# A change to a kernel

A Trainium2 kernel in raw Bass. Each change is traced through the code before it is run; then its result is given, and at the end why.

## The inputs

From the reference program:

~~~python
D_MODEL = 2048
BATCH = 1
SEQ = 512
DEPTH = 1
DEC_BATCH = 8
DEC_SEQ = 1
PAST_LEN = 2048
PAGE_SIZE = 128
MIX_DIM = D_MODEL
CONV_DIM = MIX_DIM // 4
CONV_W = 3
HG_DIM = MIX_DIM // 4
HG_HEADS = 4
HG_DK = HG_DIM // HG_HEADS
HG_CHUNK = 16
HEAD_DIM = 64
ATTN_DIM = MIX_DIM - CONV_DIM - HG_DIM
N_HEADS = ATTN_DIM // HEAD_DIM
N_KV_HEADS = N_HEADS // 4
Q_PER_KV = N_HEADS // N_KV_HEADS
KV_DIM = N_KV_HEADS * HEAD_DIM
WINDOW = 128
N_GROUPS = 4
EXPERTS_PER_GROUP = 4
N_EXPERTS = N_GROUPS * EXPERTS_PER_GROUP
TOP_K = 2
D_EXPERT = D_MODEL // 4
ALPHA = (2 * DEPTH) ** 0.25
BETA = (8 * DEPTH) ** -0.25
LN_EPS = 1e-5
RMS_EPS = 1e-6
SPLIT_SIZES = (CONV_DIM, CONV_DIM, CONV_DIM, HG_DIM, HG_DIM, HG_DIM, HG_DIM, ATTN_DIM, KV_DIM, KV_DIM)
IN_DIM = sum(SPLIT_SIZES)
kernel_name = "hymba_hybrid_conv_hgrn2_swa_hmoe_step"
F32 = jnp.float32
_drawn_inputs = setup_inputs
def setup_inputs(seed: int = 0) -> dict:
    key = jax.random.key(seed)
    ks = jax.random.split(key, 24)
    nrm = lambda k, shape, scale: jax.random.normal(k, shape, F32) * scale
    w_buf = min(WINDOW, PAST_LEN)
    return {
        "x_prompt": nrm(ks[0], (BATCH, SEQ, D_MODEL), 1.0),
        "x_sample": nrm(ks[1], (DEC_BATCH, DEC_SEQ, D_MODEL), 1.0),
        "state_conv": nrm(ks[2], (DEPTH, DEC_BATCH, CONV_W - 1, CONV_DIM), 1.0),
        "state_hgrn": nrm(ks[3], (DEPTH, DEC_BATCH, HG_HEADS, HG_DK, HG_DK), 0.5),
        "cache_k_win": nrm(ks[4], (DEPTH, DEC_BATCH, w_buf, N_KV_HEADS, HEAD_DIM), 1.0),
        "cache_v_win": nrm(ks[5], (DEPTH, DEC_BATCH, w_buf, N_KV_HEADS, HEAD_DIM), 1.0),
        "w_in": nrm(ks[6], (DEPTH, D_MODEL, IN_DIM), D_MODEL ** -0.5),
        "w_out": nrm(ks[7], (DEPTH, MIX_DIM, D_MODEL), BETA * MIX_DIM ** -0.5),
        "conv_w": nrm(ks[8], (DEPTH, CONV_W, CONV_DIM), CONV_W ** -0.5),
        "hg_lb_param": nrm(ks[9], (DEPTH, HG_DIM), 1.0),
        "hg_gain": 1.0 + nrm(ks[10], (DEPTH, HG_DK), 0.02),
        "attn_sinks": nrm(ks[11], (DEPTH, N_HEADS), 1.0),
        "ln1_g": 1.0 + nrm(ks[12], (DEPTH, D_MODEL), 0.02),
        "ln1_b": nrm(ks[13], (DEPTH, D_MODEL), 0.02),
        "w_group": nrm(ks[14], (DEPTH, D_MODEL, N_GROUPS), D_MODEL ** -0.5),
        "b_group": nrm(ks[15], (DEPTH, N_GROUPS), 0.01),
        "w_router": nrm(ks[16], (DEPTH, D_MODEL, N_EXPERTS), D_MODEL ** -0.5),
        "b_router": nrm(ks[17], (DEPTH, N_EXPERTS), 0.01),
        "w_gate": nrm(ks[18], (DEPTH, N_EXPERTS, D_MODEL, D_EXPERT), D_MODEL ** -0.5),
        "w_up": nrm(ks[19], (DEPTH, N_EXPERTS, D_MODEL, D_EXPERT), D_MODEL ** -0.5),
        "w_down": nrm(ks[20], (DEPTH, N_EXPERTS, D_EXPERT, D_MODEL), BETA * D_EXPERT ** -0.5),
        "ln2_g": 1.0 + nrm(ks[21], (DEPTH, D_MODEL), 0.02),
        "ln2_b": nrm(ks[22], (DEPTH, D_MODEL), 0.02),
    }
def setup_inputs(seed=0):
    import zlib
    import numpy as np
    out = dict(_drawn_inputs(seed))
    spreads = {}
    factors = {'hg_gain': 21.57,
     'b_group': 168.698,
     'b_router': 27.406,
     'ln2_g': 20.894,
     'ln2_b': 21.545,
     'attn_sinks': 9.04}
    for name, (base, spread) in spreads.items():
        noise = np.random.default_rng([zlib.crc32(name.encode()), seed]).standard_normal(out[name].shape)
        drawn = base * np.exp(spread * noise) if base else spread * noise
        out[name] = __import__('jax').numpy.asarray(drawn.astype(out[name].dtype))
    for name, factor in factors.items():
        out[name] = (out[name] * factor).astype(out[name].dtype)
    return out
~~~

## The kernel

This version passes the check below. Parts that the changes do not touch are left out, as marked.

~~~python
import math
from contextlib import ExitStack
import numpy as np
import concourse.bass as bass
from concourse import mybir
F32 = mybir.dt.float32
F32R = mybir.dt.float32r
F16 = mybir.dt.float16
I32 = mybir.dt.int32
ALU = mybir.AluOpType
ACT = mybir.ActivationFunctionType
AX = mybir.AxisListType
D = 2048
SEQ, DB = 512, 8
T = SEQ + DB
HALF = T // 2
NT, TT = 5, T // 5
KC = D // 128
NU = 40
# ... lines 20 to 33 left out
def feature_order():
    cc, ch, cb = 512, 1024, 0
    hq, hf, hi, hg = 1536, 2048, 2560, 3072
# ... lines 37 to 42 left out
    for h in range(4):
        out += [np.arange(b + 128 * h, b + 128 * h + 128) for b in (hq, hf, hi, hg)]
# ... lines 45 to 55 left out
NQ = 4 * NU
STEPS = [(l, qb) for l in range(2) for qb in range(4)]
def schedule():
    at = {q: [] for q in range(NQ + 40)}
    for t in range(2):
        b = (24, 56)[t]
        at[b].append(("att_setup", t))
        for i in range(8):
            at[b + 1 + 3 * i].append(("att_scores", 8 * t + i))
            at[b + 4 + 3 * i].append(("att_turn", 8 * t + i))
# ... lines 66 to 81 left out
def build(nc, a, o):
# ... lines 83 to 88 left out
    IDENT = sb("IDENT", [128, 128], F32, 0)
    ONES = sb("ONES", [128, 128], F32, 512)
    NDIST = sb("NDIST", [128, 256], F32, 1024)
    MASK = sb("MASK", [128, 8, 128], F16, 2048)
    NDS = sb("NDS", [64, 2, 128], F32, 4096)
    SM = sb("SM", [128, 512], F32, 5120)
    O_RING = 7168
    RAW = sb("RAW", [128, 2, 2048], F32, O_RING)
    HI = sb("HI", [128, 2, 2048], F32R, O_RING + 16384)
    LO = sb("LO", [128, 2, 2048], F32R, O_RING + 32768)
# ... lines 99 to 101 left out
    O_Y = O_XT + 66560
    Y = sb("Y", [128, KC, T], F32, O_Y)
    O_PR = O_Y + 33280
    PR = sb("PR", [128, 16, T], F32, O_PR)
    O_T = O_PR + 33280
# ... lines 107 to 109 left out
    KCA = sb("KCA", [128, DB, 128], F32, O_T + 10240)
    VCA = sb("VCA", [128, DB, 128], F32, O_T + 14336)
    SELF = sb("SELF", [DB, 2, 128], F32, O_T + 18432)
# ... lines 113 to 169 left out
    HIST = SM[:, 64:128].rearrange("p (j b r) -> p j b r", j=4, b=DB)
    MX = SM[:, 128:144].rearrange("p (k j) -> p k j", j=4)
    MXS = SM[:, 144:150]
    DEC = SM[:, 152:156]
    FS = [SM[:, 160:168], SM[:, 168:176]]
    ST = SM[:, 192:312].rearrange("p (i n s) -> p i n s", i=NT, n=4)
    MV = SM[:, 320:340].rearrange("p (i s) -> p i s", i=NT)
    with ExitStack() as ctx:
        def sem(name):
            return ctx.enter_context(nc.semaphore(name))
        s_const = sem("const_in")
        s_ones = sem("ones_set")
        s_x = [sem(f"x_in{g}") for g in range(8)]
        s_xh = sem("x_hi")
        s_xl = sem("x_lo")
# ... lines 185 to 190 stand in the diff
        s_grp = sem("group_done")
        s_act = sem("act_chain")
        s_dve = sem("dve_chain")
        s_vt_t = sem("v_turned")
        s_vt = sem("v_copied")
        s_sc = sem("scores_ready")
        s_mx = sem("max_ready")
        s_ex = sem("exp_ready")
        s_p = sem("probs_ready")
        s_tp = sem("probs_turned")
        s_pt = sem("probs_t_copied")
        s_pv = sem("pv_ready")
        s_yc = sem("pv_copied")
        s_kc = sem("cache_in")
        s_self = sem("self_rows_in")
        s_w_kv = sem("kv_states_out")
# ... lines 207 to 325 left out
        EBF = small("EBF", [TT, 32])
        EBI = small("EBI", [1, 32], I32)
        def used(eng, u):
            if u < NU:
                eng.wait_ge(s_acc, 2 * u + 2)
            else:
                eng.wait_ge(s_ob, 2 * (u - NU) + 2)
        block = ctx.enter_context(nc.Block())
        def acc(m):
            return BANK[:, m % 3, 0:HALF]
        MB = [BANK[:, 3 + k, :] for k in range(5)]
        def slot(u):
            return PR[:, u % 16, :]
        def passed(eng):
            eng.sem_inc(s_passed, 1)
        @block.sync
        def _(sp):
            def unit(u, w):
                if u >= 2:
# ... lines 345 to 356 stand in the diff
            vc = a["cache_v"].rearrange("b s n -> s b n")
# ... lines 358 to 378 stand in the diff
                    sp.wait_ge(h_o, h)
                sp.dma_start(S0[:, :, :], a["s0"][h]).then_inc(h_s0, 16)
            def hg3(h):
                sp.wait_ge(h_st, h + 1)
# ... lines 383 to 403 stand in the diff
            for k in range(2):
                unit(NU + k, a["w_out"][k])
            sp.wait_ge(s_grp, 10)
            sp.wait_ge(h_out, 128)
            sp.dma_start(o["cs"], CVO[:, :, :]).then_inc(c_out, 16)
            sp.wait_ge(c_out, 16)
            def residual(m):
                if m < NRT:
                    sp.wait_ge(s_yl, m + 1)
                else:
                    sp.wait_ge(s_log, (m - NRT) // 4 + 1)
                sp.dma_start(RT[:, m % NRT, :], a["xT"][:, T * m:T * m + T]).then_inc(s_r[m % NRT], 16)
            for m in range(4):
                residual(m)
            def bload(i, m0, w, j):
# ... lines 419 to 421 left out
                        sp.wait_ge(b_lo[(i - NRAW) % NHL], (i - NRAW) // NHL + 1)
                else:
                    sp.wait_ge(b_lo[(2 + i) % NHL], (2 + i) // NHL + 1 + 4 * (j - 1))
                    passed(sp)
                sp.dma_start(RAWB[:, s, :], w).then_inc(b_raw[s], 16)
            for n in range(KC):
                if n + 2 < KC:
                    unit(NU + n + 2, a["w_out"][n + 2])
                if n + 4 < KC:
                    residual(n + 4)
                if n == 0:
                    sp.wait_ge(s_yl, KC)
                    sp.dma_start(WR[:, :, :], a["wr"]).then_inc(s_wr, 16)
                    sp.dma_start(GB1[:, :, :], a["gb1"]).then_inc(s_wr, 16)
                    sp.dma_start(LG[:, :], a["ln1g"]).then_inc(s_lg, 16)
                    sp.dma_start(LB[:, :], a["ln1b"]).then_inc(s_lg, 16)
                    for t, s in ((TRI, "tri"), (IOS, "ios"), (THB, "thb"), (IO24, "io24"), (IO4, "io4"), (IO16, "io16"), (CUTS, "cuts"), (VAL, "val"), (LIM, "lim"), (RB, "rb")):
                        sp.dma_start(t[:], a[s]).then_inc(s_rc, 16)
            sp.wait_ge(s_lo, NU + 16)
            for i in range(NRAW):
                if i == 2:
                    sp.wait_ge(s_ob, 2 * KC)
                bload(i, None, (a["w_gate"], a["w_up"])[i % 2][0, :, 2048 * (i // 2):2048 * (i // 2) + 2048], 0)
            for i in range(NT):
                if i >= NT - NXD:
                    sp.wait_ge(s_x1d, i - NT + NXD + 1)
                else:
                    sp.wait_ge(s_x1, i + 1)
                sp.dma_start(x1_rows[i * TT:(i + 1) * TT, :], R[:, i, :]).then_inc(s_x1w, 16)
            sp.wait_ge(b_yw, 16)
            for i in range(NRAW, 8):
                bload(i, None, (a["w_gate"], a["w_up"])[i % 2][0, :, 2048 * (i // 2):2048 * (i // 2) + 2048], 0)
            sp.wait_ge(r_idx, 1)
            nb = sp.value_load(EBI[0:1, 31:32], min_val=8, max_val=MAXB - 1) + 1
            def gate_up(j, m0):
                e = sp.value_load(EBI[0:1, bass.ds(j, 1)], min_val=0, max_val=NE - 1)
                for i in range(8):
# ... lines 459 to 479 left out
            sp.wait_ge(b_xg, 16 * nb)
            passed(sp)
            sp.wait_ge(b_xl, 4 * nb + 4)
            passed(sp)
            sp.wait_ge(b_yw, 16 * nb + 16)
            passed(sp)
            for i in range(NT):
                for c, dst in ((0, YA), (1, YB)):
                    sp.dma_start(dst[:, i, :], y_rows[c * T + i * TT:c * T + (i + 1) * TT, :]).then_inc(f_in[i], 16)
            for i in (0, 1, 2, 4, 3):
                if i in (2, 3):
                    sp.wait_ge(f_y, i - 1)
                else:
                    sp.wait_ge(f_yd, 3 if i == 4 else i + 1)
                n = TT if i < NT - 1 else TT - DB
# ... lines 495 to 501 stand in the diff
        def _(pool):
            def lo(u):
# ... lines 504 to 513 stand in the diff
            pool.memset(XG[:, :], 0.0).then_inc(s_ones, 1)
            pool.wait_ge(s_lg, 32)
            for i in range(NT - NXD):
                pool.wait_ge(s_nrm, i + 1)
                pool.tensor_tensor(R[:, i, :], R[:, i, :], LG[:, :], ALU.mult).then_inc(s_x1g, 1)
                pool.wait_ge(s_x1g, i + 1)
                pool.tensor_tensor(R[:, i, :], R[:, i, :], LB[:, :], ALU.add).then_inc(s_x1, 1)
            pool.wait_ge(s_ones, 2)
            last_token, last_row = pool.to_reg(T - 1), pool.to_reg(2 * T - 1)
            def gather(j, landed):
                pool.tensor_copy(TIXC[:, :], TIX[:, bass.ds(j, 1)]).then_inc(b_ix, 1)
                pool.wait_ge(b_ix, j + 1)
                passed(pool)
                pool.indirect_dma_start(
                    out=XG[:, :], out_offset=None, in_=x1_rows,
                    in_offset=bass.IndirectOffsetOnAxis(ap=TIXC[:, 0:1], axis=0),
# ... lines 530 to 553 left out
            scatter(nb)
            pool.wait_ge(b_xg, 16 * nb)
            passed(pool)
            for i in range(2, NT):
                pool.wait_ge(f_in[i], 32)
                pool.tensor_tensor(YA[:, i, :], YA[:, i, :], YB[:, i, :], ALU.add).then_inc(f_ab, 1)
            pool.wait_ge(f_ln, 32)
            for i in (2, 3):
                pool.wait_ge(f_g, i + 1)
                pool.tensor_tensor(R[:, i, :], R[:, i, :], LB2[:, :], ALU.add).then_inc(f_y, 1)
        @block.scalar
        def _(act):
            chain = [0]
            def done(ins):
                chain[0] += 1
# ... lines 569 to 575 stand in the diff
            def copy_proj(m):
                u, hf = m // 2, m % 2
                act.wait_ge(s_acc, m + 1)
                if u >= 16 and hf == 0:
# ... lines 580 to 586 stand in the diff
                if u in HG0:
                    scale = DK ** -0.5
                act.activation(PR[:, u % 16, hf * HALF:(hf + 1) * HALF], acc(m), ACT.Copy, scale=scale).then_inc(s_pr, 1)
# ... lines 590 to 596 stand in the diff
            def att_scores(s):
                l, qb = STEPS[s % 8]
                k0 = 128 if qb == 0 else 0
                act.wait_ge(s_mx, s + 1)
                for j in range(4):
                    ins = act.activation(SC[:, j, k0:256], SC[:, j, k0:256], ACT.Exp, bias=MX[:, 1, j:j + 1],
                                         accum_out=MX[:, 3, j:j + 1])
                done(ins)
                act.activation(MX[:, 2, :], MX[:, 2, :], ACT.Exp).then_inc(s_ex, 1)
            def att_turn(s):
                l, qb = STEPS[s % 8]
                h0 = 1 if qb == 0 else 0
                act.wait_ge(s_tp, s + 1)
                if s >= 1:
                    act.wait_ge(s_pv, s)
                for k in range(h0, 2):
                    ins = act.activation(PT[:, k, :, :], MB[2 + k].rearrange("p (c n) -> p c n", c=4), ACT.Copy)
                ins.then_inc(s_pt, 1)
            def smp(s, t):
                if s == 0:
                    act.wait_ge(s_m[0], t + 1)
                    for k in range(2):
                        ins = act.activation(KTS[:, 4 * k:4 * k + 4, :], MB[2 + k].rearrange("p (c n) -> p c n", c=4), ACT.Copy)
                    ins.then_inc(s_m[1], 1)
                elif s == 1:
                    act.wait_ge(s_m[2], t + 1)
                    act.activation(SST[:, 0:32], MB[0][:, 0:32], ACT.Copy)
                    act.activation(SST[:, 32:64], MB[1][:, 0:32], ACT.Copy).then_inc(s_m[3], 1)
# ... lines 625 to 628 left out
                elif s == 3:
                    act.wait_ge(s_m[8], t + 1)
                    act.activation(PST[:, :], MB[3][:, 0:64], ACT.Copy).then_inc(s_m[9], 1)
# ... lines 632 to 655 left out
                act.activation(e[:, :, 0, :], runs(SF[:, :], n)[:, :, 0, :], ACT.Exp).then_inc(h_fac, 1)
            def hg_final(h):
                act.wait_ge(h_vt, h + 1)
                act.activation(VTK[:, :, :], MB[2].rearrange("p (c n) -> p c n", c=4), ACT.Copy).then_inc(h_vtc, 1)
                act.wait_ge(h_acc, 8 * h + 8)
                act.activation(EF[:, 0, 0:SEQ], PF[:, :], ACT.Exp)
                act.activation(EF[:, 1, 0:SEQ], SF[:, :], ACT.Exp).then_inc(h_fin, 1)
            def hg(s, h):
                if s == 1:
                    act.wait_ge(h_kt, h + 1)
                    act.activation(PF[:, :], MB[2], ACT.Copy).then_inc(h_ktc, 1)
                elif s == 3:
                    act.wait_ge(h_gc, h + 1)
                    act.activation(EF[:, 1, :], EF[:, 1, :], ACT.Exp, scale=-1.0).then_inc(h_ge, 1)
                elif s == 5:
# ... lines 671 to 678 stand in the diff
                if q % 2 == 0 and q >= 2:
                    copy_proj(q // 2 - 1)
                if q % 4 == 0 and q // 4 + 1 < NU:
                    hi(q // 4 + 1)
                for what, n in MIX[q]:
                    if what == "att_setup":
                        att_setup(n)
                    elif what == "att_scores":
                        att_scores(n)
                    elif what == "att_turn":
                        att_turn(n)
                    elif what.startswith("smp"):
                        smp(int(what[3:]), n)
                    elif what == "hg_prep":
                        hg_prep(n)
                    elif what == "hg_factor":
                        hg_factor(n)
                    elif what == "hg_final":
                        hg_final(n)
                    elif what in ("hg1", "hg3", "hg5"):
                        hg(int(what[2:]), n)
            hi(NU)
            copy_proj(2 * NU - 1)
            act.wait_ge(s_acc, 2 * NU)
            for c in range(KC):
                if c in (8, 12):
                    act.wait_ge(s_grp, 8 if c == 8 else 10)
                act.activation(XH[:, c, :], Y[:, c, :], ACT.Copy).then_inc(s_yh, 1)
            act.wait_ge(h_out, 128)
            def residual_copies(k):
                act.wait_ge(s_turn, 4 * k + 4)
                for i in range(NT):
                    act.activation(R[:, i, 512 * k:512 * k + 512], BANK[0:TT, 2 + i, :], ACT.Copy).then_inc(s_rcp, 1)
            for n in range(KC):
                if n + 1 < KC:
                    hi(NU + n + 1)
# ... lines 715 to 731 left out
            def bhi(i, m0, j):
# ... lines 733 to 740 left out
                act.activation(HIB[:, s, :], RAWB[:, r, :], ACT.Copy).then_inc(b_hi, 1)
# ... lines 742 to 748 left out
            def token_hi(g, j):
                act.wait_ge(b_tx, 4 * j + g + 1)
                act.activation(XGH[:, 4 * g:4 * g + 4, :], BANK[:, 2 + g % 2, :].rearrange("p (c n) -> p c n", c=4), ACT.Copy).then_inc(b_xh, 1)
            def h_hi(j):
                act.wait_ge(b_th, j + 1)
                act.activation(HTH[:, :, :], BANK[:, 6, :].rearrange("p (c n) -> p c n", c=4), ACT.Copy).then_inc(b_hh, 1)
            def out_copy(n, i, j):
                act.wait_ge(b_used, 12 * j - 3 + i)
                act.activation(YO[:, 512 * n:512 * n + 512], BANK[:, 4 + n % 2, :], ACT.Copy).then_inc(b_y, 1)
# ... lines 758 to 790 left out
            bhi(3, 0, nb)
            for n in range(1, 4):
                out_copy(n, n, nb)
            for i in range(NT):
                act.wait_ge(f_st, i + 1)
                done(act.activation(YA[:, i, :], R[:, i, :], ACT.Square, bias=MV[0:TT, i, 0:1], accum_out=MV[0:TT, i, 1:2]))
                act.activation(MV[0:TT, i, 2:3], MV[0:TT, i, 1:2], ACT.Sqrt, bias=EPS_LN[0:TT, :], scale=1.0 / D).then_inc(f_sd, 1)
                act.wait_ge(f_rs, i + 1)
                act.activation(R[:, i, :], R[:, i, :], ACT.Identity, scale=MV[0:TT, i, 2:3], bias=MV[0:TT, i, 3:4]).then_inc(f_nm, 1)
        @block.vector
        def _(dve):
            chain = [0]
            def done(ins):
                chain[0] += 1
                ins.then_inc(s_dve, 1)
# ... lines 806 to 812 stand in the diff
            done(dve.tensor_tensor(LBT, LBP, LBP, ALU.subtract))
            done(dve.tensor_scalar(LBT, LBT, 1.0, None, ALU.add))
            done(dve.reciprocal(OML, LBT))
            done(dve.tensor_tensor(LBT, LBT, OML, ALU.mult))
            done(dve.tensor_tensor(LB0, LBT, LBT, ALU.subtract))
            done(dve.tensor_scalar(OML, LB0, -1.0, 1.0, ALU.mult, ALU.add))
            def att_scores(s):
                t, (l, qb) = s // 8, STEPS[s % 8]
                k0 = 128 if qb == 0 else 0
                dve.wait_ge(s_sc, s + 1)
                if s >= 1:
                    dve.wait_ge(s_tp, s)
                for j in range(4):
                    h = 8 * t + 4 * l + j
                    src = MB[j // 2].rearrange("p (c n) -> p c n", c=2)[:, j % 2, k0:256]
                    ins = dve.scalar_tensor_tensor(SC[:, j, k0:256], NDIST[:, k0:256], SLOPE[h], src, ALU.mult, ALU.add)
# ... lines 829 to 833 left out
                dve.tensor_tensor(MX[:, 2, :], sk, MX[:, 0, :], ALU.subtract).then_inc(s_mx, 1)
# ... lines 835 to 840 left out
            def att_pv(s):
# ... lines 842 to 844 left out
                dve.tensor_copy(Y[b:b + 64, 4 * t:4 * t + 4, 128 * qb:128 * qb + 128],
                                MB[4][b:b + 64, :].rearrange("p (c n) -> p c n", c=4)).then_inc(s_yc, 1)
            def smp(s, t):
                if s == 2:
                    dve.wait_ge(s_m[4], t + 1)
                    done(dve.tensor_tensor(SSR[:, :], MB[1][0:64, 0:128], NDS[:, t, :], ALU.add))
                    done(dve.tensor_reduce(MXS[0:64, 0:1], SSR[:, :], AX.X, ALU.max))
                    sk = SINKC[0:64, t:t + 1]
                    done(dve.tensor_tensor(MXS[0:64, 0:1], MXS[0:64, 0:1], sk, ALU.max))
                    dve.tensor_scalar(MXS[0:64, 1:2], MXS[0:64, 0:1], -1.0, None, ALU.mult)
                    dve.tensor_tensor(MXS[0:64, 2:3], sk, MXS[0:64, 0:1], ALU.subtract).then_inc(s_m[5], 1)
                    dve.wait_ge(s_m[6], t + 1)
                    done(dve.tensor_tensor(MXS[0:64, 3:4], MXS[0:64, 3:4], MXS[0:64, 2:3], ALU.add))
                    done(dve.reciprocal(MXS[0:64, 3:4], MXS[0:64, 3:4]))
                    dve.tensor_scalar(SSR[:, :], SSR[:, :], MXS[0:64, 3:4], None, ALU.mult).then_inc(s_m[7], 1)
                elif s == 4:
                    dve.wait_ge(s_m[10], t + 1)
                    dve.tensor_copy(Y[:, 4 * t:4 * t + 4, SEQ:T],
                                    MB[4][:, 0:32].rearrange("p (b g) -> p g b", b=DB)).then_inc(s_grp, 1)
            def hg_prep(h):
                q0 = HG0[h]
# ... lines 866 to 872 stand in the diff
                done(dve.reciprocal(f, f))
                done(dve.tensor_scalar(f, f, OML[:, h:h + 1], LB0[:, h:h + 1], ALU.mult, ALU.add))
                dve.tensor_copy(FS[h % 2], f[:, SEQ:T]).then_inc(h_f, 1)
            def hg_k(h):
                f = slot(HG0[h] + 1)
                if h:
                    dve.wait_ge(h_out, 32 * h)
                done(dve.memset(SF[:, :], 0.0))
                dve.wait_ge(h_g, h + 1)
                dve.tensor_scalar(f, f, -1.0, 1.0, ALU.mult, ALU.add).then_inc(h_k, 1)
            def runs(tile, n):
                return tile.rearrange("p (b s n) -> p b s n", s=2, n=n)
            def hg_factor(x):
                h, l = x // 8, x % 8
                q, k = slot(HG0[h]), slot(HG0[h] + 1)
# ... lines 888 to 902 left out
            def hg_level(x):
                h, l = x // 8, x % 8
                dve.wait_ge(h_lev, 8 * h + l + 1)
                if l == 0:
                    m = MASK[:, l:l + 1, :].to_broadcast([128, 4, 128])
                    dve.tensor_tensor(AT[:, :, :], MB[0].rearrange("p (c n) -> p c n", c=4), m, ALU.mult).then_inc(h_acc, 1)
                else:
                    n = 1 << (l - 1)
                    m = runs(MASK[:, l, :], n)[:, :, 1, :].unsqueeze(1).to_broadcast([128, 4, 64 // n, n])
# ... lines 912 to 915 left out
            def hg(s, h):
# ... lines 917 to 955 left out
                elif s == 5:
# ... lines 957 to 959 left out
                    dve.tensor_tensor(Y[:, 8 + h, :], TMP[:, :], g, ALU.mult).then_inc(s_grp, 1)
            def conv(j):
                cc, ch, cb = (slot(CV0[j] + k) for k in range(3))
                dve.wait_ge(s_pr, 2 * CV0[j] + 6)
                y = Y[:, 12 + j, :]
# ... lines 965 to 976 left out
            for q in range(NQ):
                for what, n in MIX[q]:
                    if what == "att_scores":
                        att_scores(n)
                    elif what == "att_pv":
                        att_pv(n)
                    elif what.startswith("smp"):
                        smp(int(what[3:]), n)
                    elif what == "hg_prep":
                        hg_prep(n)
                    elif what == "hg_k":
                        hg_k(n)
                    elif what == "hg_factor":
                        hg_factor(n)
                    elif what == "hg_level":
                        hg_level(n)
                    elif what in ("hg0", "hg1", "hg2", "hg3", "hg4", "hg5"):
                        hg(int(what[2:]), n)
                    elif what == "conv":
                        conv(n)
            for c in range(KC):
# ... lines 998 to 1000 left out
                dve.tensor_tensor(XL[:, c, :], Y[:, c, :], XH[:, c, :].bitcast(F32), ALU.subtract).then_inc(s_yl, 1)
# ... lines 1002 to 1035 left out
            done(tt(LO_G[:, :, :], LO_G[:, :, :], T20[:, :, :], ALU.subtract))
# ... lines 1037 to 1044 left out
            tt(G4[1][:, :, :], gl, bc(col(GM), TT, NT, 4), ALU.subtract).then_inc(r_e, 1)
# ... lines 1046 to 1052 left out
            done(ts(G4[2][:, :, :], G4[0][:, :, :], 0.5, -NEG, ALU.subtract, ALU.mult))
# ... lines 1054 to 1063 left out
            tt(DIF[:, :], V2[:, :], V1[:, :], ALU.subtract).then_inc(r_e, 1)
# ... lines 1065 to 1081 left out
            tt(ONE[:, :, :], GE[:, :, 0:MAXB + 1], GE[:, :, 1:MAXB + 2], ALU.subtract)
# ... lines 1083 to 1112 left out
            def blo(i, m0, j):
                s, r = (i % NHL, i % NRAW) if m0 is None else ((2 + i) % NHL, (2 + i) % NRAW)
                dve.wait_ge(b_hi, i + 1 if m0 is None else 12 * j + i - 3)
                dve.tensor_tensor(LOB[:, s, :], RAWB[:, r, :], HIB[:, s, :].bitcast(F32), ALU.subtract).then_inc(b_lo[s], 1)
# ... lines 1117 to 1121 left out
            def token_lo(g, j):
                dve.wait_ge(b_xh, 4 * j + g + 1)
                dve.tensor_tensor(XGL[:, 4 * g:4 * g + 4, :], BANK[:, 2 + g % 2, :].rearrange("p (c n) -> p c n", c=4),
                                  XGH[:, 4 * g:4 * g + 4, :].bitcast(F32), ALU.subtract).then_inc(b_xl, 1)
            def h_lo(j):
                dve.wait_ge(b_hh, j + 1)
                dve.tensor_tensor(HTL[:, :, :], BANK[:, 6, :].rearrange("p (c n) -> p c n", c=4), HTH[:, :, :].bitcast(F32),
                                  ALU.subtract).then_inc(b_hl, 1)
# ... lines 1130 to 1192 left out
            rstd(3)
            gained(2)
            gained(3)
            rstd(4)
            gained(4)
            shifted(4)
        @block.tensor
        def _(pe):
            def products(bank, hw, lw, hf, c, ready):
                cols = slice(hf * HALF, (hf + 1) * HALF)
                pe.matmul(bank, hw[:, c, :], XH[:, c, cols], start=(c == 0), stop=False)
                pe.matmul(bank, hw[:, c, :], XL[:, c, cols], start=False, stop=False)
                ins = pe.matmul(bank, lw[:, c, :], XH[:, c, cols], start=False, stop=(c == KC - 1))
                if c == KC - 1:
                    ins.then_inc(ready, 1)
# ... lines 1208 to 1216 stand in the diff
                    for hf in range(2):
                        products(acc(hf), hw, lw, hf, c, s_acc)
            def quarter(u, hf, kq):
                m = 2 * u + hf
                if hf == 0 and kq == 0:
                    pe.wait_ge(s_hi, u + 1)
                    pe.wait_ge(s_lo, u + 1)
                if kq == 0 and m >= 3:
                    pe.wait_ge(s_pr, m - 2)
                hw = HI[:, u % 2, :].rearrange("p (c n) -> p c n", c=KC)
                lw = LO[:, u % 2, :].rearrange("p (c n) -> p c n", c=KC)
                for c in range(8 * kq, 8 * kq + 8):
                    products(acc(m), hw, lw, hf, c, s_acc)
            def att_setup(t):
                u0 = ATT0[t]
                pe.wait_ge(s_pr, 2 * u0 + 12)
                pe.wait_ge(s_const, 160)
                if t:
                    pe.wait_ge(s_grp, t)
                for c in range(4):
                    ins = pe.transpose(MB[2][:, 128 * c:128 * c + 128], slot(u0 + 1)[:, 128 * c:128 * c + 128], IDENT[:, :])
                ins.then_inc(s_vt_t, 1)
                for k in range(2):
                    ins = pe.transpose(MB[3][0:DB, 128 * k:128 * k + 128], slot(u0 + k)[:, SEQ:T], IDENT[:, :])
                ins.then_inc(s_vt_t, 1)
            def att_scores(s):
# ... lines 1243 to 1247 left out
                for j in range(4):
                    dst = MB[j // 2].rearrange("p (c n) -> p c n", c=2)[:, j % 2, k0:256]
                    ins = pe.matmul(dst, slot(u0 + 2 + j)[b:b + 64, 128 * qb:128 * qb + 128],
                                    slot(u0)[b:b + 64, 128 * qb - 128 + k0:128 * qb + 128], start=True, stop=True)
                ins.then_inc(s_sc, 1)
            def att_turn(s):
# ... lines 1254 to 1258 left out
                for k in range(1 if qb == 0 else 0, 2):
                    for j in range(4):
                        ins = pe.transpose(MB[2 + k][:, 128 * j:128 * j + 128], SC[:, j, 128 * k:128 * k + 128], IDENT[:, :])
                ins.then_inc(s_tp, 1)
            def att_pv(s):
# ... lines 1264 to 1268 left out
                ks = [1] if qb == 0 else [0, 1]
                for k in ks:
                    ins = pe.matmul(MB[4][b:b + 64, :], VT[:, qb - 1 + k, b:b + 64], PT[:, k, :, :],
                                    start=(k == ks[0]), stop=(k == 1))
                ins.then_inc(s_pv, 1)
            def smp(s, t):
                u0 = ATT0[t]
                if s == 0:
                    pe.wait_ge(s_kc, 32 * (t + 1))
                    pe.wait_ge(s_self, 32 * (t + 1))
                    pe.wait_ge(s_pt, 8 * t + 8)
                    for b in range(DB):
                        ins = pe.transpose(MB[2 + b // 4][:, 128 * (b % 4):128 * (b % 4) + 128], KCA[:, b, :], IDENT[:, :])
# ... lines 1282 to 1291 left out
                elif s == 2:
                    pe.wait_ge(s_m[3], t + 1)
                    pe.transpose(MB[1][0:64, 0:128], SST[:, :], IDENT[:, :]).then_inc(s_m[4], 1)
                elif s == 3:
                    pe.wait_ge(s_m[7], t + 1)
                    pe.transpose(MB[3][:, 0:64], SSR[:, :], IDENT[0:64, 0:64]).then_inc(s_m[8], 1)
                elif s == 4:
                    pe.wait_ge(s_m[9], t + 1)
                    pe.wait_ge(s_yc, 8 * t + 8)
                    for b in range(DB):
                        for l in range(2):
                            c = 32 * l + 4 * b
                            ins = pe.matmul(MB[4][64 * l:64 * l + 64, 4 * b:4 * b + 4], VCA[:, b, 64 * l:64 * l + 64],
                                            PST[:, c:c + 4], start=True, stop=True)
                    ins.then_inc(s_m[10], 1)
            def hg_level(x):
# ... lines 1308 to 1316 left out
                for c in range(4):
                    cols = slice(128 * c, 128 * c + 128)
                    if l == 0:
                        ins = pe.matmul(MB[0][:, cols], k[:, cols], q[:, cols], start=True, stop=True)
                    else:
                        n = 1 << (l - 1)
                        qq = QF[:, z, cols].rearrange("p (b s n) -> p b s n", s=2, n=n)[:, :, 1, :]
                        ins = pe.matmul(MB[l % 2][:, 64 * c:64 * c + 64], QF[:, z, cols], qq, start=True, stop=True)
                ins.then_inc(h_lev, 1)
                if l == 4:
                    v = slot(HG0[h] + 2)
                    for c in range(4):
                        ins = pe.transpose(MB[2][:, 128 * c:128 * c + 128], v[:, 128 * c:128 * c + 128], IDENT[:, :])
                    ins.then_inc(h_vt, 1)
            def spread(h, c):
# ... lines 1332 to 1334 left out
                for b in range(4):
                    t = SEQ + 4 * c + b
                    ins = pe.transpose(MB[4][:, 128 * b:128 * b + 128], v[:, t:t + 1].to_broadcast([128, 128]), IDENT[:, :])
                ins.then_inc(h_vb, 1)
            def hg(s, h):
# ... lines 1340 to 1342 left out
                elif s == 1:
                    pe.wait_ge(h_ks, h + 1)
                    pe.wait_ge(h_vtc, h + 1)
                    for c in range(4):
                        ins = pe.transpose(MB[2][:, 128 * c:128 * c + 128], EF[:, 1, 128 * c:128 * c + 128], IDENT[:, :])
# ... lines 1348 to 1354 left out
                elif s == 4:
# ... lines 1356 to 1358 left out
                    for c in range(4):
                        cols = slice(128 * c, 128 * c + 128)
                        pe.matmul(MB[0][:, cols], VTK[:, c, :], AT[:, c, :], start=True, stop=(c == 0))
                        if c:
                            pe.matmul(MB[0][:, cols], SF[:, 128 * c - 128:128 * c], QF[:, 0, cols], start=False, stop=True)
# ... lines 1364 to 1371 left out
            for q in range(NQ):
# ... lines 1373 to 1376 left out
                for what, n in MIX[q]:
                    if what == "att_setup":
                        att_setup(n)
                    elif what == "att_scores":
                        att_scores(n)
                    elif what == "att_turn":
                        att_turn(n)
                    elif what == "att_pv":
                        att_pv(n)
                    elif what.startswith("smp"):
                        smp(int(what[3:]), n)
                    elif what == "hg_level":
                        hg_level(n)
                    elif what in ("hg0", "hg1", "hg2", "hg4", "hg5"):
                        hg(int(what[2:]), n)
            def turn(n):
# ... lines 1393 to 1396 left out
                    pe.wait_ge(s_rcp, NT * (n // 4))
                for i in range(NT):
                    ins = pe.transpose(BANK[0:TT, 2 + i, 128 * (n % 4):128 * (n % 4) + 128], RT[:, n % NRT, i * TT:(i + 1) * TT], IDENT[:, :])
                ins.then_inc(s_turn, 1)
            def router(k):
                if k == 0:
                    pe.wait_ge(s_gw, 1)
                    for j, w in ((400, GW), (420, WR)):
                        for c in range(KC):
                            pe.matmul(BANK[0:TT, 7, j:j + 20], ONES[:, 0:TT], w[:, c, :], start=(c == 0), stop=(c == KC - 1))
                for i in range(NT):
                    for c in range(4):
                        ins = pe.matmul(BANK[0:TT, 7, 100 * k + 20 * i:100 * k + 20 * i + 20], RT[:, (4 * k + c) % NRT, i * TT:(i + 1) * TT],
                                        GW[:, 4 * k + c, :], start=(c == 0), stop=(c == 3))
                ins.then_inc(s_log, 1)
            for n in range(KC):
                u = NU + n
                pe.wait_ge(s_hi, u + 1)
                pe.wait_ge(s_lo, u + 1)
                if n == 0:
                    pe.wait_ge(s_pr, 2 * NU)
                hw = HI[:, u % 2, :].rearrange("p (c n) -> p c n", c=KC)
                lw = LO[:, u % 2, :].rearrange("p (c n) -> p c n", c=KC)
                if n == 0:
                    for c in range(KC):
                        pe.wait_ge(s_yl, c + 1)
                        for hf in range(2):
                            products(BANK[:, hf, 0:HALF], hw, lw, hf, c, s_ob)
                    continue
                for hf in range(2):
                    pe.wait_ge(s_rt, 2 * n + hf - 1)
                    for c in range(KC):
                        products(BANK[:, hf, 0:HALF], hw, lw, hf, c, s_ob)
                    if hf == 0 and n >= 1:
                        turn(n - 1)
                        if n % 4 == 0:
                            router(n // 4 - 1)
# ... lines 1434 to 1452 left out
            def tokens(g, j):
# ... lines 1454 to 1457 left out
                for c in range(4):
                    ins = pe.transpose(BANK[:, 2 + g % 2, 128 * c:128 * c + 128], XG[:, 4 * g + c:D:KC], IDENT[:, :])
# ... lines 1460 to 1477 left out
            def turn_h(j):
# ... lines 1479 to 1481 left out
                for c in range(4):
                    ins = pe.transpose(BANK[:, 6, 128 * c:128 * c + 128], H[:, c:512:4], IDENT[:, :])
# ... lines 1484 to 1510 left out
def kernel(x_prompt, x_sample, state_conv, state_hgrn, cache_k_win, cache_v_win,
           w_in, w_out, conv_w, hg_lb_param, hg_gain, attn_sinks, ln1_g, ln1_b,
# ... lines 1513 to 1517 left out
    arrays = {
        "xT": x.reshape(T, KC, 128).transpose(2, 1, 0).reshape(128, KC * T),
        "w_in": A(w_in)[0][:, feature_order()].reshape(KC, 128, NU, 128).transpose(2, 1, 0, 3).reshape(NU, 128, 2048),
# ... lines 1521 to 1550 left out
    arrays |= {
        "ident": np.eye(128, dtype=f),
        "ndist": np.where((dist >= 0) & (dist < WIN), -dist, NEG).astype(f),
        "mask": np.stack(levels, axis=1).astype(np.float16),
        "nds": (-slope[:, :, None] * (127 - np.arange(128))[None, None, :].astype(f)).astype(f),
# ... lines 1556 to 1565 left out
    outs = {"yp": (SEQ, D), "ys": (DB, D), "cs": (128, 4, 18), "hp": (4, 128, 128), "hs": (4, 128, DB, 128),
            "kp": (2, 128, 128), "vp": (2, 128, 128), "ks": (2, 128, DB, 128), "vs": (2, 128, DB, 128)}
# ... lines 1568 to 1575 left out
    return (
# ... lines 1577 to 1583 left out
        r["ks"].transpose(2, 1, 0, 3).reshape(1, DB, WIN, 4, HD),
        r["vp"].transpose(1, 0, 2).reshape(1, 1, WIN, 4, HD),
        r["vs"].transpose(2, 1, 0, 3).reshape(1, DB, WIN, 4, HD),
    )
~~~

## The check

Each version is built for the chip and then run in the instruction-level simulator with its race detector on. The run must end, and the outputs must be finite and agree with the reference within bounds. A version can fail by a data race, a semaphore race, a deadlock, NaN or inf, wrong values, a read of memory that it has not written, or a refusal by the build. The simulator fills memory that was never written with NaN and refuses most reads of bytes that still belong to an earlier tile.

## Change 1, to the kernel above

~~~diff
--- before.py
+++ after.py
@@ -185,6 +185,8 @@
         s_raw = [sem(f"weights_in{s}") for s in range(2)]
         s_hi = sem("weights_hi")
         s_lo = sem("weights_lo")
+        s_w0 = [sem(f"first_weights_in{k}") for k in range(4)]
+        s_hi0 = sem("first_weights_hi")
         s_lo0 = sem("first_weights_lo")
         s_acc = sem("proj_ready")
         s_pr = sem("proj_copied")
@@ -345,12 +347,15 @@
                     sp.wait_ge(s_lo, u - 1)
                 sp.dma_start(RAW[:, u % 2, :], w).then_inc(s_raw[u % 2], 16)
             xr = a["xT"].rearrange("p (g n) -> p g n", g=8)
-            unit(0, a["w_in"][0])
-            for g in range(8):
-                sp.dma_start(Y[:, 2 * g:2 * g + 2, :], xr[:, g, :]).then_inc(s_x[g], 16)
+            for k in range(4):
+                sp.dma_start(RAW[:, 0, 512 * k:512 * k + 512], a["w_in"][0, :, 512 * k:512 * k + 512]).then_inc(s_w0[k], 16)
+                for g in (2 * k, 2 * k + 1):
+                    sp.dma_start(Y[:, 2 * g:2 * g + 2, :], xr[:, g, :]).then_inc(s_x[g], 16)
             unit(1, a["w_in"][1])
-            for t, s in ((IDENT, "ident"), (NDIST, "ndist"), (MASK, "mask"), (NDS, "nds")):
+            unit(2, a["w_in"][2])
+            for t, s in ((IDENT, "ident"), (NDIST, "ndist"), (MASK, "mask")):
                 sp.dma_start(t[:], a[s]).then_inc(s_const, 16)
+            sp.dma_start(NDS[:, :, 1:128], a["nds"][:, :, 0:127]).then_inc(s_const, 16)
             for t, s in ((SINK, "sink"), (SINKC[0:64, :], "sinkc"), (GAIN, "gain"), (LBP, "lbp"), (CW, "cw"), (SM[:, 64:128], "hist")):
                 sp.dma_start(t, a[s]).then_inc(s_const, 16)
             kc = a["cache_k"].rearrange("b s n -> s b n")
@@ -358,21 +363,23 @@
             def caches(t):
                 if t:
                     sp.wait_ge(s_grp, t)
-                    sp.wait_ge(s_w_kv, 64 * t)
+                    sp.wait_ge(s_w_kv, 128 * t)
                 for dst, src in ((KCA, kc), (VCA, vc)):
-                    sp.dma_start(dst[0:127, :, :], src[1:128, :, 128 * t:128 * t + 128]).then_inc(s_kc, 16)
+                    sp.dma_start(dst[:, :, :], src[:, :, 128 * t:128 * t + 128]).then_inc(s_kc, 16)
             def att_setup(t):
                 sp.wait_ge(s_vt, 2 * t + 2)
-                sp.dma_start(KCA[127:128, :, :], SELF[:, 0, :]).then_inc(s_self, 16)
-                sp.dma_start(VCA[127:128, :, :], SELF[:, 1, :]).then_inc(s_self, 16)
+                sp.wait_ge(s_kc, 32 * (t + 1))
+                sp.dma_start(KCA[0:1, :, :], SELF[:, 0, :]).then_inc(s_self, 16)
+                sp.dma_start(VCA[0:1, :, :], SELF[:, 1, :]).then_inc(s_self, 16)
                 k_slot = slot(ATT0[t])
                 sp.dma_start(o["kp"][t], k_slot[:, SEQ - WIN:SEQ]).then_inc(s_w_kv, 16)
                 sp.dma_start(o["vp"][t], VT[:, 3, :]).then_inc(s_w_kv, 16)
             def smp0(t):
-                sp.wait_ge(s_kc, 32 * (t + 1))
                 sp.wait_ge(s_self, 32 * (t + 1))
-                sp.dma_start(o["ks"][t], KCA[:, :, :]).then_inc(s_w_kv, 16)
-                sp.dma_start(o["vs"][t], VCA[:, :, :]).then_inc(s_w_kv, 16)
+                for out, src in ((o["ks"][t], KCA), (o["vs"][t], VCA)):
+                    sp.dma_start(out[0:112], src[1:113, :, :]).then_inc(s_w_kv, 16)
+                    sp.dma_start(out[112:127], src[113:128, :, :]).then_inc(s_w_kv, 16)
+                    sp.dma_start(out[127:128], src[0:1, :, :]).then_inc(s_w_kv, 16)
             def hg_states(h):
                 if h:
                     sp.wait_ge(h_out, 32 * h)
@@ -383,21 +390,24 @@
                 sp.dma_start(o["hp"][h], SF[:, 384:512]).then_inc(h_out, 16)
                 sp.wait_ge(h_sn, 2 * h + 2)
                 sp.dma_start(o["hs"][h], S0[:, :, :]).then_inc(h_out, 16)
-            caches(0)
             for q in range(NQ):
-                if q % 4 == 0 and q // 4 + 2 < NU:
+                if q % 4 == 0 and 3 <= q // 4 + 2 < NU:
                     unit(q // 4 + 2, a["w_in"][q // 4 + 2])
+                if q == 5:
+                    caches(0)
+                elif q == 62:
+                    caches(1)
                 for what, n in MIX[q]:
                     if what == "att_setup":
-                        if n == 1:
-                            caches(1)
-                        att_setup(n)
+                        pass
+                    elif what == "att_turn" and n % 8 == 1:
+                        att_setup(n // 8)
                     elif what == "smp0":
                         smp0(n)
                     elif what == "hg_k":
                         if n == 0:
                             sp.wait_ge(s_grp, 2)
-                            sp.wait_ge(s_w_kv, 128)
+                            sp.wait_ge(s_w_kv, 256)
                         hg_states(n)
                     elif what == "hg3":
                         hg3(n)
@@ -495,7 +505,7 @@
                 sp.dma_start(o["yp"][i * TT:i * TT + n, :], R[0:n, i, :]).then_inc(f_out, 16)
             sp.dma_start(o["ys"], R[TT - DB:TT, NT - 1, :]).then_inc(f_out, 16)
             sp.wait_ge(f_out, 16 * (NT + 1))
-            sp.wait_ge(s_w_kv, 128)
+            sp.wait_ge(s_w_kv, 256)
             sp.wait_ge(h_out, 128)
             sp.wait_ge(c_out, 16)
         @block.gpsimd
@@ -504,10 +514,6 @@
                 pool.wait_ge(s_hi, u + 1)
                 pool.tensor_tensor(LO[:, u % 2, :], RAW[:, u % 2, :], HI[:, u % 2, :].bitcast(F32), ALU.subtract).then_inc(s_lo, 1)
             pool.memset(ONES[:, :], 1.0).then_inc(s_ones, 1)
-            pool.wait_ge(s_hi, 1)
-            for k in range(4):
-                cols = slice(512 * k, 512 * k + 512)
-                pool.tensor_tensor(LO[:, 0, cols], RAW[:, 0, cols], HI[:, 0, cols].bitcast(F32), ALU.subtract).then_inc(s_lo if k == 3 else s_lo0, 1)
             for u in range(1, NU + 16):
                 lo(u)
             pool.wait_ge(s_ob, 2 * KC)
@@ -569,7 +575,7 @@
                 ins.then_inc(s_act, 1)
                 act.wait_ge(s_act, chain[0])
             def hi(u):
-                act.wait_ge(s_raw[u % 2], 16 * (u // 2 + 1))
+                act.wait_ge(s_raw[u % 2], 16 * (u // 2 + u % 2))
                 if u >= 2:
                     used(act, u - 2)
                 act.activation(HI[:, u % 2, :], RAW[:, u % 2, :], ACT.Copy).then_inc(s_hi, 1)
@@ -580,7 +586,7 @@
                     g = [0] * 6 + [1] * 6 + [2 + k // 4 for k in range(16)]
                     act.wait_ge(s_grp, g[u - 16] + 1)
                     if u - 16 in (0, 6):
-                        act.wait_ge(s_w_kv, 64 * (1 + (u - 16) // 6))
+                        act.wait_ge(s_w_kv, 128 * (1 + (u - 16) // 6))
                 scale = 1.0
                 if u in range(2, 6) or u in range(8, 12):
                     scale = HD ** -0.5
@@ -590,7 +596,7 @@
             def att_setup(t):
                 act.wait_ge(s_vt_t, 2 * t + 1)
                 if t:
-                    act.wait_ge(s_w_kv, 64 * t)
+                    act.wait_ge(s_w_kv, 128 * t)
                 act.activation(VT[:, :, :], MB[2].rearrange("p (c n) -> p c n", c=4), ACT.Copy).then_inc(s_vt, 1)
                 act.wait_ge(s_vt_t, 2 * t + 2)
                 act.activation(SELF[:, :, :], MB[3][0:DB, 0:256].rearrange("p (c n) -> p c n", c=2), ACT.Copy).then_inc(s_vt, 1)
@@ -671,8 +677,11 @@
                     act.wait_ge(h_ss, h + 1)
                     act.activation(QF[:, 1, 0:SEQ], MB[1], ACT.Sqrt, bias=EPS_RMS, scale=1.0 / DK)
                     act.activation(QF[:, 1, SEQ:T], MB[2][:, 0:DB], ACT.Sqrt, bias=EPS_RMS, scale=1.0 / DK).then_inc(h_rt, 1)
-            hi(0)
             for g in range(8):
+                if g % 2 == 0:
+                    cols = slice(256 * g, 256 * g + 512)
+                    act.wait_ge(s_w0[g // 2], 16)
+                    act.activation(HI[:, 0, cols], RAW[:, 0, cols], ACT.Copy).then_inc(s_hi if g == 6 else s_hi0, 1)
                 act.wait_ge(s_x[g], 16)
                 act.activation(XH[:, 2 * g:2 * g + 2, :], Y[:, 2 * g:2 * g + 2, :], ACT.Copy).then_inc(s_xh, 1)
             for q in range(NQ):
@@ -806,7 +815,12 @@
                 dve.wait_ge(s_dve, chain[0])
             dve.memset(EPS_LN, LN_EPS)
             dve.memset(EPS_RMS, RMS_EPS)
+            dve.memset(NDS[:, :, 0:1], 0.0)
             for g in range(8):
+                if g % 2 == 0:
+                    cols = slice(256 * g, 256 * g + 512)
+                    dve.wait_ge(s_hi if g == 6 else s_hi0, 1 if g == 6 else g // 2 + 1)
+                    dve.tensor_tensor(LO[:, 0, cols], RAW[:, 0, cols], HI[:, 0, cols].bitcast(F32), ALU.subtract).then_inc(s_lo if g == 6 else s_lo0, 1)
                 dve.wait_ge(s_xh, g + 1)
                 dve.tensor_tensor(XL[:, 2 * g:2 * g + 2, :], Y[:, 2 * g:2 * g + 2, :], XH[:, 2 * g:2 * g + 2, :].bitcast(F32), ALU.subtract).then_inc(s_xl, 1)
             dve.wait_ge(s_const, 160)
@@ -866,7 +880,7 @@
                 f = slot(q0 + 1)
                 dve.wait_ge(s_pr, 2 * q0 + 8)
                 if h == 0:
-                    dve.wait_ge(s_w_kv, 128)
+                    dve.wait_ge(s_w_kv, 256)
                 dve.tensor_scalar(f, f, -44.0, None, ALU.max).then_inc(h_clamp, 1)
                 dve.wait_ge(h_e, h + 1)
                 done(dve.tensor_scalar(f, f, 1.0, None, ALU.add))
@@ -1208,9 +1222,9 @@
             def first_unit():
                 hw = HI[:, 0, :].rearrange("p (c n) -> p c n", c=KC)
                 lw = LO[:, 0, :].rearrange("p (c n) -> p c n", c=KC)
-                pe.wait_ge(s_hi, 1)
                 for c in range(KC):
                     if c % 4 == 0:
+                        pe.wait_ge(s_hi0, c // 4 + 1) if c < 12 else pe.wait_ge(s_hi, 1)
                         pe.wait_ge(s_lo0, c // 4 + 1) if c < 12 else pe.wait_ge(s_lo, 1)
                     if c % 2 == 0:
                         pe.wait_ge(s_xl, c // 2 + 1)
~~~

### Trace

1. Hunks in the diff's order.
   - Semaphores: adds `s_w0[0..3]` and `s_hi0`; `s_lo0` stays.
   - SP start: unit 0 arrives in four column chunks on `s_w0`. `unit(2)` moves ahead of the constants. `NDS` loads into columns 1 to 127.
   - Caches: `KCA`/`VCA` take all 128 partitions. The self rows go to partition 0. The outputs split into three DMAs each, so `s_w_kv` thresholds double.
   - SP loop: `caches(0)` at q=5, `caches(1)` at q=62, `att_setup` at `att_turn` 1 and 9.
   - SP end: 256.
   - Pool: unit 0's LO block is removed.
   - ACT: `s_raw` threshold, 128-based waits, chunked HI of unit 0.
   - DVE: memset of `NDS` column 0, chunked LO of unit 0, 256.
   - PE: `s_hi0` waits in `first_unit`.

2. Do the `s_raw` counts still fit? Unit 0 no longer increments `s_raw[0]`. `16 * (u // 2 + u % 2)` gives u=1: 16, u=2: 16, u=3: 32, u=4: 32. Even units 2 and 4 are the first and second DMAs on `s_raw[0]`; odd units 1 and 3 are the first and second on `s_raw[1]`. The counts match.

3. Are the chunks of unit 0 aligned? ACT at g=0, 2, 4, 6 takes `cols = slice(256 * g, 256 * g + 512)`, so starts 0, 512, 1024, 1536, each after `s_w0[g // 2]` reaches 16. DVE waits for `s_hi0` 1, 2, 3 and then `s_hi` 1. PE at c=0, 4, 8 waits for `s_hi0` and `s_lo0` 1, 2, 3, and at c=12 for `s_hi` 1 and `s_lo` 1. Columns 128c match. The HI side closes, since ACT alone increments `s_hi0` and `s_hi`.

4. Constants: three, one and six DMAs make 10 × 16 = 160, as the waits expect. `NDS[:, :, 0:1]` is the memset and 1:128 the DMA: disjoint bytes. The DVE reader is `smp(2)`, after many `done` waits. The old row i held cache row i+1 with `nds` entry i; the new row j holds cache row j with entry j-1. Row 0 is the newest key with distance 0. Values agree.

5. `s_w_kv`: `att_setup` adds 32 and `smp0` adds 6 × 16 = 96, so 128 per t and 256 in all. Outputs 0..111, 112..126 and 127 come from rows 1..112, 113..127 and 0, covering 128 rows. The self-row DMA waits for `s_kc` at 32(t+1), so its write to partition 0 follows the full cache load.

6. Can the moved cache calls hang or overwrite? `att_turn` 1 stands at q=24+4+3=31 and `att_turn` 9 at q=63. `caches(1)` at q=62 waits for `s_grp` 1 and `s_w_kv` 128. PE's `att_setup(1)` at q=56 already waits for `s_grp` 1, so stage smp4 of t=0 must come before it, and smp0 before that. SP has therefore issued `smp0(0)` by q=62, given program order that PE already relies on. The exact smp placement is in left-out lines. `s_grp` 1 covers the readers of KCA and VCA on PE, and `s_w_kv` 128 covers the output DMAs. SELF and VT are rewritten by ACT only after `s_w_kv` 128. `att_setup(1)` follows SP's own wait for 128, so its increments cannot meet that earlier threshold.

7. Does `unit(2)` hang the start? It waits for `s_lo` at `u - 1` = 1 before the constants are issued. The first LO on DVE needs `s_hi` and `s_xh`, which need only weight and x DMAs already issued. No cycle.

8. Who can bring `s_lo` to 1? In the version before, Pool made all four chunks of unit 0 and then `lo(1)` in its own queue, so one engine incremented `s_lo` in order. Now DVE makes the first increment at g=6: `.then_inc(s_lo if g == 6 else s_lo0, 1)`. Pool goes from `pool.memset(ONES[:, :], 1.0)` straight to `lo(1)`, which waits for `s_hi` 2 only and increments `s_lo`.
   The removed block took with it the in-queue order between the two.

9. Does `s_hi` 2 imply that DVE's fourth chunk is done? ACT's order is HI chunk 3 (`s_hi`=1), XH g=6, XH g=7, then at q=0 `hi(1)`, which waits for `s_raw[1]` 16. `used` applies only for u ≥ 2. ACT waits for nothing from DVE here, and `unit(1)` on SP waits for nothing. So `s_hi` may reach 2 while DVE is still on an earlier XL or on chunk 3. Pool may then increment `s_lo` from 0 to 1 ahead of DVE. The Trainium skill's overview says engines run in parallel and synchronise only through semaphores, so the likely durations give no order.

10. Does the ambiguity matter to a waiter? PE at c=12 waits for `s_lo` 1, and then for `s_xl` 7; DVE's seventh XL comes after the LO chunk in its queue, so PE's data would still be protected. SP's `unit(2)` waits for `s_lo` 1 alone, and then writes `RAW[:, 0, :]`, whose columns 1536..2047 DVE is reading for that chunk. If Pool's increment satisfies the wait, the DMA overwrites bytes still in use. Neither wait can tell which engine incremented.

11. Do later counts have the same fault? `lo(2)` needs `s_hi` 3, whose `hi(2)` waits for `s_acc` 2, which PE gives only after the whole first unit and so after DVE's LO. Value 2 then needs both increments. Only value 1 is ambiguous. LO slot 0's rewrite is closed by the same chain.

12. Weighed: the cache rotation, counts and NDS shift hold. The fault is `s_lo`, raised by DVE and Pool with no order between their increments, and awaited at 1 by SP and PE. The unordered RAW write is its consequence, while the ambiguous wait is met first. The forecast is a semaphore race on `s_lo`.

Verdict before the run: it fails with a semaphore race (chance of passing: 12 in 100).

### Result

The version failed with a semaphore race.

~~~text
SemaphoreRace: Pool (I-641) increments semaphore 115:weights_lo from 1 to 2 and is not ordered after SP (I-163)'s wait for it >= 1, which can be met by DVE (I-1974) (incremented it to 1) and also by this update: on hardware the wait may pass after either.
~~~

## Trying a fix

Steps 8 to 10 found it: weights_lo is s_lo, DVE (I-1974) is chunk 3, Pool (I-641) is lo(1), and SP (I-163) is the wait in unit(2). Pool must wait for the first increment; a wait before lo(1) serves SP and PE alike.

~~~diff
--- before.py
+++ after.py
@@ -515,4 +515,5 @@
                 pool.tensor_tensor(LO[:, u % 2, :], RAW[:, u % 2, :], HI[:, u % 2, :].bitcast(F32), ALU.subtract).then_inc(s_lo, 1)
             pool.memset(ONES[:, :], 1.0).then_inc(s_ones, 1)
+            pool.wait_ge(s_lo, 1)
             for u in range(1, NU + 16):
                 lo(u)
~~~

Pool's first increment of s_lo now follows DVE's, so the value 1 can only mean the fourth chunk, for SP and PE alike, and all counts stay. DVE's chunk needs only ACT and the first DMAs, neither of which needs lo(1), so no cycle arises. The remaining risk is a hidden fault in the cache rotation, whose smp positions stand in left-out lines; its printed counts agree. Chance of passing: 88 in 100.

The patched version passed the check.

The run confirms that one wait on Pool removes the reported race and that the rest of change 1 passes with it; the patched version was not run on a chip. It cures the fault, since the first count now always precedes `lo(1)`. It gives up the overlap of Pool's subtraction with DVE's work on unit 0. The cache positions in left-out lines passed only together with the rest.

## Why change 1 failed

For a wait for at least a count, an increment that it did not count is safe when ordered after the wait, or after the increments that it counted; the race rule faults one ordered after neither if the wait can also be met by it in place of a counted one, as by Pool's here. In the first passing kernel Pool's queue made every `s_lo` increment, unit 0's before `lo(1)`, so the second condition held.

On a chip the code would let Pool's increment release a DMA into `RAW[:, 0, :]` while DVE still reads columns 1536 to 2047. Pool must first process 2048 columns, so whether that happens is unclear; not run.

The trace in hindsight. The forecast was right, and steps 8 to 10 decided it. One slip, in step 7: "The first LO on DVE needs `s_hi` and `s_xh`". The first LO chunk waits for `s_hi0` 1 alone; only the fourth, which raises `s_lo`, waits for `s_hi` 1, so the absence of a cycle still holds. Step 6 leaned on left-out smp placements, and the pass of the patched version supports it, since the cache code is unchanged there. The second fault named, the unordered write into RAW slot 0, is gone in the patched version: `s_lo` reaches 1 only through DVE's fourth chunk, which follows the other three in DVE's queue.

To carry over. When part of a unit's work moves to another engine but keeps its old counting semaphore, check whether the two engines' increments are ordered. If they are not, ask of each wait which engine could satisfy it, and what the waiter then reads or overwrites. An increment that is ordered after the wait is safe too.
